# A change to a kernel

A Trainium2 kernel in raw Bass. Each change is traced through the code before it is run; then its result is given, and at the end why.

## The inputs

From the reference program:

~~~python
D_MODEL = 1024
BATCH = 1
SEQ = 2048
DEPTH = 1
CHUNK = 64
N_META = 16
HEAD_DIM = 64
A_HEADS = 8
A_KV_HEADS = 2
A_WINDOW = 128
A_WINDOW_CHUNKS = A_WINDOW // CHUNK
B_HEADS = 8
B_KV_RANK = 128
IDX_HEADS = 8
IDX_DIM = 64
TOPK_MAX = 256
B_Q_BLOCK = 64
D_FF = -(-8 * D_MODEL // (3 * 256)) * 256
DEEPNORM_ALPHA = (2 * DEPTH) ** 0.25
DEEPNORM_BETA = (8 * DEPTH) ** -0.25
A_Q = A_HEADS * HEAD_DIM
A_KV = A_KV_HEADS * HEAD_DIM
B_Q = B_HEADS * HEAD_DIM
IN_COLS = (A_Q, A_KV, A_KV, B_Q, B_KV_RANK, IDX_HEADS * IDX_DIM, IDX_DIM, IDX_HEADS, 2 * D_MODEL)
IN_WIDTH = sum(IN_COLS)
kernel_name = "hybrid_swa_sink_dsa_gated_deepnorm"
_drawn_inputs = setup_inputs
def setup_inputs(seed: int = 0) -> dict:
    key = jax.random.key(seed)
    ks = jax.random.split(key, 24)
    def nrm(k, shape, scale):
        return jax.random.normal(k, shape, jnp.float32) * scale
    beta = DEEPNORM_BETA
    return {
        "x": nrm(ks[0], (BATCH, SEQ, D_MODEL), 1.0),
        "meta_tokens": nrm(ks[1], (N_META, D_MODEL), 1.0),
        "ln0_g": 1.0 + nrm(ks[2], (D_MODEL,), 0.02),
        "ln0_b": nrm(ks[3], (D_MODEL,), 0.02),
        "w_in": nrm(ks[4], (DEPTH, D_MODEL, IN_WIDTH), D_MODEL ** -0.5),
        "b_gate": nrm(ks[5], (DEPTH, 2 * D_MODEL), 0.02),
        "kv_norm_g": 1.0 + nrm(ks[6], (DEPTH, B_KV_RANK), 0.02),
        "w_uk": nrm(ks[7], (DEPTH, B_HEADS, B_KV_RANK, HEAD_DIM), B_KV_RANK ** -0.5),
        "w_uv": nrm(ks[8], (DEPTH, B_HEADS, B_KV_RANK, HEAD_DIM), B_KV_RANK ** -0.5),
        "k_idx_g": 1.0 + nrm(ks[9], (DEPTH, IDX_DIM), 0.02),
        "k_idx_b": nrm(ks[10], (DEPTH, IDX_DIM), 0.02),
        "sinks": nrm(ks[11], (DEPTH, A_HEADS), 0.5),
        "w_o_a": nrm(ks[12], (DEPTH, A_Q, D_MODEL), A_Q ** -0.5 * beta),
        "w_o_b": nrm(ks[13], (DEPTH, B_Q, D_MODEL), B_Q ** -0.5 * beta),
        "w_out": nrm(ks[14], (DEPTH, D_MODEL, D_MODEL), D_MODEL ** -0.5 * beta),
        "ln1_g": 1.0 + nrm(ks[15], (DEPTH, D_MODEL), 0.02),
        "ln1_b": nrm(ks[16], (DEPTH, D_MODEL), 0.02),
        "w_ff_gate": nrm(ks[17], (DEPTH, D_MODEL, D_FF), D_MODEL ** -0.5),
        "w_ff_up": nrm(ks[18], (DEPTH, D_MODEL, D_FF), D_MODEL ** -0.5),
        "w_ff_down": nrm(ks[19], (DEPTH, D_FF, D_MODEL), D_FF ** -0.5 * beta),
        "ln2_g": 1.0 + nrm(ks[20], (DEPTH, D_MODEL), 0.02),
        "ln2_b": nrm(ks[21], (DEPTH, D_MODEL), 0.02),
    }
def setup_inputs(seed=0):
    import zlib
    import numpy as np
    out = dict(_drawn_inputs(seed))
    spreads = {}
    factors = {'meta_tokens': 8.0,
     'b_gate': 8.0,
     'kv_norm_g': 8.0,
     'k_idx_g': 5.134,
     'k_idx_b': 6.364,
     'sinks': 8.0,
     'ln1_g': 2.748,
     'ln1_b': 2.729,
     'ln2_g': 2.953,
     'ln2_b': 2.749}
    for name, (base, spread) in spreads.items():
        noise = np.random.default_rng([zlib.crc32(name.encode()), seed]).standard_normal(out[name].shape)
        drawn = base * np.exp(spread * noise) if base else spread * noise
        out[name] = __import__('jax').numpy.asarray(drawn.astype(out[name].dtype))
    for name, factor in factors.items():
        out[name] = (out[name] * factor).astype(out[name].dtype)
    return out
~~~

## The kernel

This version passes the check below. Parts that the changes do not touch are left out, as marked.

~~~python
from contextlib import ExitStack
import concourse.bass as bass
from concourse import mybir
ALU = mybir.AluOpType
ACT = mybir.ActivationFunctionType
AX = mybir.AxisListType.X
F32 = mybir.dt.float32
F32R = mybir.dt.float32r
I32 = mybir.dt.int32
BF16 = mybir.dt.bfloat16
P = 128
D = 1024
KT = D // P
SEQ = 2048
META = 16
L = SEQ + META
CHUNK = 64
HEADS = 8
# ... lines 19 to 27 left out
LP = L + PAD
# ... lines 29 to 34 left out
WIN = 2 * CHUNK + CHUNK
WA = META + WIN
TINY, TOP = 2.0 ** -126, 3e38
MANTISSA = 23
EXPONENTS = [64, 32, 16, 8, 4, 2, 1]
ROUNDS = len(EXPONENTS) + 1 + MANTISSA
TILES = SEQ // P
STEPS = TILES * HEADS
# ... lines 43 to 50 stand in the diff
OWN_SEARCHES = 3
PRODUCTS = ["A11", "A12", "S2", "S1", "S3", "A22", "S4"]
DOWN = ["A11", "A12", "S2", "S1", "S3", "S4", "A22"]
CELL, NPASS, RING, LEAD = 4 * GROUP, 2, 4, 3
def f32(ap):
    return ap.bitcast(F32)
class Scope(ExitStack):
    def __init__(self, nc, tag):
        super().__init__()
        self.nc, self.tag, self.all_sems = nc, tag, []
    def sb(self, name, shape, dt=F32):
        return self.enter_context(self.nc.sbuf_tensor(f"{self.tag}_{name}", shape, dt))
    def ps(self, name, shape):
        return self.enter_context(self.nc.psum_tensor(f"{self.tag}_{name}", shape, F32))
    def sem(self, name):
        self.all_sems.append(self.enter_context(self.nc.semaphore(f"{self.tag}_{name}")))
        return self.all_sems[-1]
    def sems(self, name, n=2):
        return [self.sem(f"{name}{i}") for i in range(n)]
# ... lines 70 to 78 left out
def width(t):
    return META + P * (t + 1)
# ... lines 81 to 89 left out
def piece_steps():
    def columns(n):
        m, (t, h), q = n + IDX_AHEAD, divmod(n, HEADS), (n + HEADS) // (2 * HEADS)
        index = width(m // HEADS) + 200 if 0 <= m < STEPS else 0
        tally = 2 * width(2 * q + 2) + 3200 if 0 <= q < LATE - 1 else 0
        chosen = [1, 2, 1, 2, 1, 1, 1, 0][h] * width(t + 1) if 0 < t < 2 * LATE - 1 else 0
# ... lines 96 to 114 left out
UNITS, LOADS = unit_order()
LAST_OF_LOAD = {k: max(u for u, x in enumerate(UNITS) if x[2] == k) for k in range(len(LOADS))}
LAST_OF_GROUP = {g: max(u for u, x in enumerate(UNITS) if x[1] == g) for g in range(NG)}
PIECE_STEPS = piece_steps()
def pieces_in(n):
    return [divmod(p, KT) for p in PIECE_STEPS.get(n, [])]
def units_in(n):
# ... lines 122 to 128 stand in the diff
        ident = s.sb("ident", [P, P])
        raw = [s.sb(f"raw{u}", [P, KT, P]) for u in range(2)]
        first_hi, first_lo = s.sb("first_hi", [P, KT, P], F32R), s.sb("first_lo", [P, KT, P], F32R)
        id_ready = s.sem("id_ready")
        first_loaded = s.sems("first_loaded")
        of_units = (s.sems("w_loaded"), s.sem("hi_ready"), s.sem("lo_ready"), s.sem("acc_ready"), s.sem("acc_copied"), s.sems("stored", 3), s.sems("h_loaded"),
                    s.sem("g_loaded"), s.sem("key_loaded"), s.sem("nat_ready"), s.sem("square_ready"), s.sem("var_ready"), s.sem("rstd_ready"),
# ... lines 136 to 142 stand in the diff
        with Scope(nc, "ln") as a:
            xt = [a.sb(f"x{u}", [P, D]) for u in range(2)]
            spare = [late_score[1][:, c // 2, c % 2 * D:c % 2 * D + D] for c in range(4)] + [late_score[0][:, c, 0:D] for c in range(2)]
            raws = [t[:, :, :] for t in raw] + [t.rearrange("p (k c) -> p k c", k=KT) for t in spare]
            hm_hi, hm_lo = a.sb("hm_hi", [P, KT, META], F32R), a.sb("hm_lo", [P, KT, META], F32R)
            held_hi = [a.sb(f"held_hi{c}", [P, KT, P], F32R) for c in range(len(FIRST_CHUNKS))]
            held_lo = [a.sb(f"held_lo{c}", [P, KT, P], F32R) for c in range(len(FIRST_CHUNKS))]
# ... lines 150 to 156 left out
            part = [late_score[0][:, c, D:D + GROUP] for c in range(2)] + [wuk_t[:, :, :].rearrange("p j c -> p (j c)")]
# ... lines 158 to 161 left out
            x_loaded, w_loaded = a.sems("x_loaded"), a.sems("w_loaded", len(FIRST_CHUNKS))
            var_ready, rstd_ready, centered, scaled, h_ready = a.sem("var_ready"), a.sem("rstd_ready"), a.sem("centered"), a.sem("scaled"), a.sem("h_ready")
            h_stored = a.sems("h_stored", 3)
# ... lines 165 to 167 left out
            part_stored, kept_stored = a.sems("part_stored", 3), a.sems("kept_stored")
            next_hi_ready, next_lo_ready = of_units[1], of_units[2]
            TOKENS = [(META + P * i, P, P * i) for i in range(TILES)] + [(0, META, None)]
# ... lines 171 to 174 left out
            def split_of(tiles, meta, i):
                return tiles[i // TPG % 2][:, :, i % TPG * P:i % TPG * P + P] if i < TILES else meta[:, :, :]
            def sums_behind(i):
                return [2 * (i - TPG), 2 * (i - TPG) + 1] if TPG <= i < TILES else []
# ... lines 179 to 184 left out
            with nc.Block() as block:
                @block.sync
                def _(sp):
                    def load(i):
# ... lines 189 to 191 left out
                        sp.dma_start(xt[i % 2][0:n, :], meta_tokens if r is None else x[0, r:r + P, :]).then_inc(x_loaded[i % 2], 16)
                    def store(i):
                        col, n, r = TOKENS[i]
                        sp.wait_ge(h_ready, i + 1)
                        sp.dma_start(h0[col:col + n, :], hb[i % 3][0:n, :]).then_inc(h_stored[i % 3], 16)
                    def store_sum(k):
# ... lines 198 to 200 left out
                        sp.dma_start(proj[row:row + P, col:col + width_of(g)], part[k % 3][:, 0:width_of(g)]).then_inc(part_stored[k % 3], 16)
                    def keep(g):
                        sp.wait_ge(lo_ready, ready_at(g))
                        sp.dma_start(h_kept[g, 0], f32(h_hi[g][:, :, :]).rearrange("p k c -> p (k c)")).then_inc(kept_stored[g], 16)
                        sp.dma_start(h_kept[g, 1], f32(h_lo[g][:, :, :]).rearrange("p k c -> p (k c)")).then_inc(kept_stored[g], 16)
                    load(0)
                    sp.dma_start(gain[:, :], ln0_g.rearrange("(a d) -> a d", a=1).to_broadcast([P, D])).then_inc(gb_loaded, 16)
                    load(1)
                    sp.dma_start(shift[:, :], ln0_b.rearrange("(a d) -> a d", a=1).to_broadcast([P, D])).then_inc(gb_loaded, 16)
                    sp.wait_ge(zero_ready, 1)
                    sp.dma_start(proj[R_KA:R_KA + P, 0:PAD], zeros[:, 0:PAD]).then_inc(zero_stored, 16)
                    for half_cols in range(2):
                        sp.dma_start(v_nat[0:PAD, half_cols * 64:half_cols * 64 + 64], zeros[0:PAD, 0:PAD]).then_inc(zero_stored, 16)
# ... lines 214 to 367 left out
            done_with = a.all_sems
        with Scope(nc, "se") as a:
# ... lines 370 to 384 left out
            w_idx = a.sb("w_idx", [P, TILES, HEADS])
            query_key = a.sb("query_key", [P, L])
            dist = a.sb("dist", [P, L])
            score = late_score
            ints = score[1][:, 0, :].bitcast(I32)
# ... lines 390 to 397 left out
            above, left = a.sb("above", [P, 2]), a.sb("left", [P, 2])
            powers, steps = a.sb("powers", [P, MANTISSA]), a.sb("steps", [P, 2, MANTISSA])
            eights = a.sb("eights", [P, 3, 8])
            half = a.sb("half", [P, 2])
            acc = [a.ps(f"acc{u}", [P, GROUP]) for u in range(2)]
            nat, back = a.ps("nat", [P, 512]), a.ps("back", [P, 512])
            big_i = [a.ps(f"big_i{u}", [P, 1024]) for u in range(2)]
# ... lines 405 to 411 stand in the diff
                many = 1 if width(t) < 400 else max(2, len(blocks(t)))
                size = -(-width(t) // many // META) * META
                return [(a, min(size, width(t) - a)) for a in range(0, width(t), size)]
            idx_at = {item: i for i, item in enumerate((m, b) for m in range(STEPS) for b in range(len(cuts(m // HEADS))))}
            def index_blocks(m):
                return len(cuts(m // HEADS)) if 0 <= m < STEPS else 0
            def handed(q):
                return max(0, q - 1 - OWN_SEARCHES)
            def search_a(n, half):
                q, at = divmod(n + HEADS, 2 * HEADS)
                return (q + 1, 2 * at - 1 + half) if 0 <= q < LATE - 1 else (None, None)
            def search_b(n, half):
                q, at = divmod(n, 2 * HEADS)
                return (q + 1, 2 * at - 1 + half) if 0 <= q < LATE - 1 else (None, None)
            def selected(n):
                t, h = divmod(n, HEADS)
                return (t + 1, h) if 0 < t < 2 * LATE - 1 else (None, None)
            def score_of(t):
                return score[t // 2 % 2][:, t % 2, 0:width(t)]
            def one(tile, c):
                return tile[:, c:c + 1]
            def measured(n):
                if n < HEADS:
                    return {-15: 0, -10: 1}.get(n)
                return n // HEADS + 1 if n % HEADS == 6 and n // HEADS + 1 < 2 * LATE else None
            def flat(tile):
                return tile[:, :, :].rearrange("p k c -> p (k c)")
            with nc.Block() as block:
                @block.sync
                def _(sp):
                    sp.dma_start(wi_all, proj[R_WI:R_WI + HEADS, PAD + META:LP]).then_inc(wi_loaded, 16)
                    sp.dma_start(wuk.rearrange("r (h d) -> r h d", h=HEADS), w_uk[0].rearrange("h r d -> r h d")).then_inc(wi_loaded, 16)
                    sp.dma_start(bias_rows[:, :], b_gate[0].rearrange("(c p) -> c p", p=P)).then_inc(wi_loaded, 16)
                    sp.dma_start(cg[:, :], kv_norm_g.to_broadcast([P, P])).then_inc(g_loaded, 16)
                    sp.dma_start(kg[:, :], k_idx_g.to_broadcast([P, DH])).then_inc(g_loaded, 16)
                    sp.dma_start(kb[:, :], k_idx_b.to_broadcast([P, DH])).then_inc(g_loaded, 16)
                    def load_keys(j):
# ... lines 449 to 451 left out
                        for dst, r, rows in ((cin, R_CB, P), (kin, R_KI, DH), (vin, R_VA, P)):
                            sp.dma_start(dst[0:rows, 0:n], proj[r:r + rows, first + PAD:first + PAD + n]).then_inc(key_loaded, 16)
# ... lines 454 to 456 left out
                    def load_group(g):
                        sp.wait_ge(acc_ready, LAST_OF_GROUP[g + 2] + 1)
                        sp.dma_start(f32(flat(h_hi[g])), h_kept[g, 0]).then_inc(h_loaded[g], 16)
                        sp.dma_start(f32(flat(h_lo[g])), h_kept[g, 1]).then_inc(h_loaded[g], 16)
                    def load_qi(t):
# ... lines 462 to 464 left out
                        for half in range(2):
                            sp.dma_start(qi[half * DH:half * DH + DH, :, :],
                                         proj[R_QI:R_QI + 512, cols].rearrange("(h d) c -> d h c", d=DH)).then_inc(qi_loaded, 16)
                    def store_row(u):
# ... lines 469 to 471 left out
                        sp.dma_start(proj[chunk * P:chunk * P + P, col:col + GROUP], row[u % 3][:, :]).then_inc(stored[u % 3], 16)
# ... lines 473 to 477 left out
                    def store_natural(j):
                        first, n = KEY_TILES[j]
                        sp.wait_ge(square_ready, j + 1)
                        sp.dma_start(v_nat[first + PAD:first + PAD + n, :], vn[0:n, :]).then_inc(v_stored, 16)
                        sp.wait_ge(norm_ready, j + 1)
                        sp.dma_start(c_nat_kept[first:first + n, :], cn[j % 2][0:n, :]).then_inc(n_stored[j % 2], 16)
                    def store_distances(t):
                        sp.wait_ge(dist_ready, t + 1)
                        sp.dma_start(dist_kept[t, :, 0:width(t)], dist[:, 0:width(t)]).then_inc(dist_stored, 16)
# ... lines 487 to 490 left out
                    for n in range(FIRST_STEP, LAST_STEP + 1):
                        m = n + IDX_AHEAD
                        for u in units_in(n):
# ... lines 494 to 499 left out
                                store_row(u - 1)
                            if u < NK:
                                store_natural(u)
                            if 3 <= u < NK + 3:
                                store_keys(u - 3)
                            for r in range(2):
                                if u == LAST_OF_GROUP[r + 2]:
# ... lines 507 to 512 stand in the diff
                        if measured(n - 1) is not None:
                            store_distances(measured(n - 1))
                    store_row(len(UNITS) - 1)
                    for v in range(3):
                        sp.wait_ge(stored[v], 16 * len(range(v, len(UNITS), 3)))
                    sp.wait_ge(v_stored, 16 * NK)
                    for u in range(2):
                        sp.wait_ge(n_stored[u], 16 * len(range(u, NK, 2)))
                        sp.wait_ge(c_stored[u], 32 * len(range(u, NK, 2)))
                    sp.wait_ge(dist_stored, 16 * 2 * LATE)
                @block.gpsimd
                def _(pool):
# ... lines 525 to 551 left out
                    def orient(q, c):
# ... lines 553 to 565 left out
                        pool.sem_inc(sign_ready[c], 1)
                        pool.sem_inc(cand_ready[c], 1)
                    def judge(q, c, r):
# ... lines 569 to 571 left out
                        if r < len(EXPONENTS):
# ... lines 573 to 575 left out
                            pool.tensor_scalar(one(cand, c), one(step, c), down, one(cand, c), ALU.add, ALU.mult).then_inc(cand_ready[c], 1)
                        elif r == len(EXPONENTS):
# ... lines 578 to 586 left out
                            pool.tensor_tensor(one(cand, c), one(cand, c), steps[:, c, 0:1], ALU.add).then_inc(cand_ready[c], 1)
# ... lines 588 to 593 left out
                        else:
# ... lines 595 to 597 left out
                            if i < MANTISSA - 1:
                                pool.tensor_tensor(one(cand, c), one(base, c), one(step, c), ALU.add).then_inc(cand_ready[c], 1)
# ... lines 600 to 605 left out
                    def settle_a(q):
# ... lines 607 to 609 left out
                        pool.sem_inc(kth_ready[0], 1)
                    def settle_first(q):
# ... lines 612 to 614 left out
                        pool.tensor_tensor(fix_cand[:, :], one(kth, 1), steps[:, 1, MANTISSA - 1:MANTISSA], ALU.subtract).then_inc(fix_ready, 1)
# ... lines 616 to 618 left out
                    def settle_second(q):
                        pool.wait_ge(fix_counted, q)
# ... lines 621 to 624 left out
                        pool.tensor_tensor(one(kth, 1), one(kth, 1), one(sign, 1), ALU.mult).then_inc(kth_ready[1], 1)
# ... lines 626 to 634 left out
                    def part_b(n, half):
                        q, r = search_b(n, half)
                        if n > 0 and n % (2 * HEADS) == 0 and half == 0 and n // (2 * HEADS) < LATE:
# ... lines 638 to 646 left out
                    for n in range(FIRST_STEP, LAST_STEP + 1):
# ... lines 648 to 659 left out
                        if m >= 0 and m % HEADS == 4 and m // HEADS + 1 < TILES:
                            low_index(m // HEADS + 1)
                @block.tensor
                def _(pe):
# ... lines 664 to 713 left out
                    def turn_constants():
# ... lines 715 to 717 left out
                        for t in range(TILES):
# ... lines 719 to 734 left out
                def _(act):
# ... lines 736 to 778 left out
                    def orient(q):
                        t = 2 * q + 1
                        act.wait_ge(idx_done, t + 1)
                        if q > 1:
                            act.wait_ge(fix_ready, q - 1)
                        act.activation(junk_s[:, 0:width(t)], score_of(t), ACT.Sign, accum_out=one(count, 1)).then_inc(count_ready[1], 1)
                    def flip(q):
                        t = 2 * q + 1
                        act.wait_ge(sign_ready[1], q)
                        act.activation(score_of(t), score_of(t), ACT.Identity, scale=one(sign, 1))
                        act.drain()
                    def tally(q, r):
                        t, i = 2 * q + 1, r - len(EXPONENTS) - 1
                        if i <= 0:
                            act.wait_ge(cand_ready[1], (len(EXPONENTS) + 2) * (q - 1) + r + 1)
# ... lines 794 to 810 left out
                    act.activation(w_idx[:, :, :], back[:, 0:TILES * HEADS].rearrange("p (t h) -> p t h", h=HEADS), ACT.Copy,
# ... lines 812 to 814 left out
                    for j in range(HEADS // 2):
                        act.activation(wuk_t[:, j, :], nat[:, j * P:j * P + P], ACT.Copy, scale=neg_scale[:, j:j + 1])
# ... lines 817 to 819 left out
                    for n in range(FIRST_STEP, LAST_STEP + 1):
# ... lines 821 to 838 left out
                        if m >= 0 and m % HEADS == 3 and m // HEADS + 1 < TILES:
# ... lines 840 to 843 left out
                def _(dve):
# ... lines 845 to 868 left out
                    def low_keys(j):
                        first, n = KEY_TILES[j]
                        dve.wait_ge(key_hi, j + 1)
                        dve.tensor_tensor(cl[j % 2][:, 0:n], back[:, 0:n], f32(ch[j % 2][:, 0:n]), ALU.subtract)
                        dve.tensor_tensor(ki_lo[:, first:first + n], back[:, P:P + n], f32(ki_hi[:, first:first + n]), ALU.subtract).then_inc(key_lo, 1)
                    def sum_index(m, b):
                        t, h = divmod(m, HEADS)
# ... lines 876 to 881 stand in the diff
                        else:
                            dve.scalar_tensor_tensor(out=out, in0=rel[i % RELS][:, 0:wb], scalar=w_idx[:, t, h:h + 1], in1=out,
                                                     op0=ALU.mult, op1=ALU.add).then_inc(rel_free, 1)
                        dve.drain()
                    def hide(t):
                        dve.memset(score_of(t)[0:DH, width(t) - CHUNK:width(t)], -BIG)
                        dve.drain()
                        dve.sem_inc(idx_done, 1)
                    def orient(q):
                        if handed(q):
                            dve.wait_ge(kth_ready[0], handed(q))
                        dve.tensor_scalar(junk_v[:, 0:width(2 * q)], score_of(2 * q), 0.0, None, ALU.is_ge, ALU.add, accum_out=one(count, 0)).then_inc(count_ready[0], 1)
                    def flip(q):
                        dve.wait_ge(sign_ready[0], q)
# ... lines 896 to 927 left out
                    def tally(q, r):
                        t, own = 2 * q, q <= OWN_SEARCHES
                        if not own or r == 0:
                            dve.wait_ge(cand_ready[0], q + (ROUNDS - 1) * handed(q) + r)
# ... lines 932 to 938 left out
                    def tally_fix(q):
                        t = 2 * q + 1
                        dve.wait_ge(fix_ready, q)
                        dve.tensor_scalar(greater[:, 0:width(t)], score_of(t), fix_cand[:, :], None, ALU.is_ge, ALU.add,
                                          accum_out=fix_count[:, :]).then_inc(fix_counted, 1)
                    def restore(t):
                        c, x = t % 2, score_of(t)
                        if c:
                            dve.wait_ge(kth_ready[1], t // 2)
                        elif t // 2 > OWN_SEARCHES:
                            dve.wait_ge(kth_ready[0], handed(t // 2) + 1)
# ... lines 950 to 1015 left out
                    def distances(t):
                        w = width(t)
                        if t:
                            dve.wait_ge(dist_stored, 16 * t)
# ... lines 1020 to 1025 left out
                        dve.sem_inc(dist_ready, 1)
# ... lines 1027 to 1043 left out
                    for n in range(FIRST_STEP, LAST_STEP + 1):
# ... lines 1045 to 1060 left out
                        for b in range(index_blocks(m))[1:]:
                            sum_index(m, b)
                        if index_blocks(m) and m % HEADS == HEADS - 1:
                            hide(m // HEADS)
                        if t:
                            select(t, at, 1)
                        if n == -15:
                            first_pair()
# ... lines 1069 to 1075 stand in the diff
        c_nat = s.sb("c_nat", [P, 17 * P])
        wuv = s.sb("wuv", [P, HEADS, DH])
        qa, qb = s.sb("qa", [P, HEADS // 2, P]), s.sb("qb", [P, HEADS // 2, P])
        v_win = s.sb("v_win", [WH, 2, P])
        ql_hi, ql_lo = [s.sb(f"ql_hi{u}", [P, HEADS, P], F32R) for u in range(2)], [s.sb(f"ql_lo{u}", [P, HEADS, P], F32R) for u in range(2)]
        p_t = [s.sb(f"p_t{u}", [P, 4, P]) for u in range(PT)]
        ctx_t = s.sb("ctx_t", [P, HEADS, P])
        o_nat = [s.sb(f"o_nat{b}", [P, HEADS * DH]) for b in range(2)]
# ... lines 1084 to 1100 left out
        greater, equal = s.sb("greater", [P, L], BF16), s.sb("equal", [P, L], BF16)
        junk_v, junk_s = s.sb("junk_v", [P, L], BF16), s.sb("junk_s", [P, L], BF16)
        undo = s.sb("undo", [P, 4])
        count, wanted, sign = s.sb("count", [P, 2]), s.sb("wanted", [P, 2]), s.sb("sign", [P, 2])
        step, base, cand = s.sb("step", [P, 2]), s.sb("base", [P, 2]), s.sb("cand", [P, 2])
        kth, fix_count, fix_cand = s.sb("kth", [P, 4]), s.sb("fix_count", [P, 1]), s.sb("fix_cand", [P, 1])
        limit, verdict = s.sb("limit", [P, 1]), s.sb("verdict", [P, 1])
# ... lines 1108 to 1113 stand in the diff
        id_ready, const_ready, w_loaded, c_loaded = s.sem("id_ready"), s.sem("const_ready"), s.sem("w_loaded"), s.sems("c_loaded")
        iota_ready, iota_used = s.sem("iota_ready"), s.sem("iota_used")
        qa_loaded, qb_loaded, v_loaded, dist_loaded = s.sem("qa_loaded"), s.sem("qb_loaded"), s.sem("v_loaded"), s.sems("dist_loaded")
        q_scaled = s.sem("q_scaled")
        count_ready, sign_ready, cand_ready, kth_ready = s.sems("count_ready"), s.sems("sign_ready"), s.sems("cand_ready"), s.sems("kth_ready")
        fix_ready, fix_counted = s.sem("fix_ready"), s.sem("fix_counted")
        log_ready, log_free, u_ready, p_ready = s.sem("log_ready"), s.sem("log_free"), s.sem("u_ready"), s.sem("p_ready")
        turn_ready, turn_free, pt_free = s.sems("turn_ready"), s.sems("turn_free"), s.sems("pt_free", PT)
# ... lines 1122 to 1127 stand in the diff
            return [keys_of[a:a + 4] for a in range(0, len(keys_of), 4)]
        def transposed_in(n):
            t, h = divmod(n, HEADS)
            latents = [("latent", n, f) for f in range(len(fours(t)))]
            cut = (len(latents) + 1) // 2
            first, second = latents[:cut], latents[cut:]
            if h in (2, 4) and t:
# ... lines 1135 to 1155 left out
        turn_order += [("out", TILES - 1, 0), ("out", TILES - 1, 1)]
        turn_at = {item: divmod(i, 2)[::-1] for i, item in enumerate(turn_order)}
        pt_at = {item: divmod(i, PT)[::-1] for i, item in enumerate(x for x in turn_order if x[0] != "out")}
        log_at = {item: i for i, item in enumerate(log_order)}
        misc_order = [("absorbed", 0, 0), ("absorbed", 0, 1)]
        for t in range(TILES):
            misc_order += [("product_b", t - 1)] * (t > 0) + [("absorbed", t + 1, 0), ("absorbed", t + 1, 1)] * (t + 1 < TILES)
            misc_order.append(("product_a", t))
# ... lines 1164 to 1170 stand in the diff
                    return q, n - first - 1
            return None, None
        def nth(q, many):
            return (q - LATE) * many
        def k_of(c, q):
            return 2 * (q % 2) + c
        def one(tile, c):
# ... lines 1178 to 1180 left out
        with nc.Block() as block:
            @block.sync
            def _(sp):
                cols = slice(PAD + META, PAD + META + P)
                sp.dma_start(qb[:, :, :], proj[R_QB:R_QB + 512, cols].rearrange("(j p) c -> p j c", p=P)).then_inc(qb_loaded, 16)
                sp.dma_start(wuv[:, :, :], w_uv[0].rearrange("h r d -> r h d")).then_inc(w_loaded, 16)
                sp.dma_start(sink_u[:, :], sinks.to_broadcast([P, HEADS])).then_inc(w_loaded, 16)
                for half in range(2):
                    sp.dma_start(k_win[half * DH:half * DH + DH, :, 0:META],
                                 proj[R_KA:R_KA + P, PAD:PAD + META].rearrange("(k d) c -> d k c", d=DH)).then_inc(w_loaded, 16)
                sp.dma_start(v_win[0:META, 0, :], v_nat[PAD:PAD + META, :]).then_inc(w_loaded, 16)
# ... lines 1192 to 1198 left out
                def load_distances(t):
                    if t >= 2:
                        sp.wait_ge(log_free, log_at["log", HEADS * (t - 1) - 1, len(blocks(t - 2)) - 1] + 1)
                    sp.dma_start(dist[t % 2][:, 0:width(t)], dist_kept[t, :, 0:width(t)]).then_inc(dist_loaded[t % 2], 16)
                def load_qb(t):
                    sp.wait_ge(misc_ready, misc_at["absorbed", t - 1, 1] + 1)
                    cols = slice(t * P + PAD + META, t * P + PAD + META + P)
                    sp.dma_start(qb[:, :, :], proj[R_QB:R_QB + 512, cols].rearrange("(j p) c -> p j c", p=P)).then_inc(qb_loaded, 16)
                def load_window(t):
# ... lines 1208 to 1211 left out
                    sp.dma_start(qa[:, :, :], proj[R_QA:R_QA + 512, cols].rearrange("(j p) c -> p j c", p=P)).then_inc(qa_loaded, 16)
                    for half in range(2):
                        sp.dma_start(k_win[half * DH:half * DH + DH, :, META:WA],
                                     proj[R_KA:R_KA + P, w0:w0 + WIN].rearrange("(k d) c -> d k c", d=DH)).then_inc(qa_loaded, 16)
                def load_values(t):
# ... lines 1217 to 1219 left out
                    sp.dma_start(v_win[META:WH, 0, :], v_nat[w0:w0 + WH - META, :]).then_inc(v_loaded, 16)
                    sp.dma_start(v_win[:, 1, :], v_nat[w0 + WH - META:w0 + WH - META + WH, :]).then_inc(v_loaded, 16)
                def store(branch, t):
                    sp.wait_ge(out_ready, 2 * t + branch + 1)
                    sp.dma_start(attn[branch * 512:branch * 512 + 512, t * P:t * P + P].rearrange("(j p) c -> p j c", p=P),
                                 o_t[branch][:, :, :]).then_inc(attn_stored, 16)
                load_distances(0)
# ... lines 1227 to 1232 stand in the diff
                            sp.sem_clear(sem)
                    load_qb(t + 1)
                    if 0 < t < 2 * LATE - 1:
                        load_distances(t + 1)
                    load_window(t + 1)
                    if t:
                        store(0, t - 1)
                        store(1, t - 1)
                    load_values(t + 1)
                store(0, TILES - 2)
                store(1, TILES - 2)
                store(0, TILES - 1)
                store(1, TILES - 1)
                sp.wait_ge(attn_stored, 32 * TILES)
            @block.gpsimd
            def _(pool):
# ... lines 1249 to 1283 left out
                def orient(q, c):
# ... lines 1285 to 1297 left out
                    pool.sem_inc(sign_ready[c], 1)
                    pool.sem_inc(cand_ready[c], 1)
                def judge(q, c, r):
# ... lines 1301 to 1303 left out
                    if r < len(EXPONENTS):
# ... lines 1305 to 1307 left out
                        pool.tensor_scalar(one(cand, c), one(step, c), down, one(cand, c), ALU.add, ALU.mult).then_inc(cand_ready[c], 1)
                    elif r == len(EXPONENTS):
# ... lines 1310 to 1318 left out
                        pool.tensor_tensor(one(cand, c), one(cand, c), steps[:, c, 0:1], ALU.add).then_inc(cand_ready[c], 1)
# ... lines 1320 to 1325 left out
                    else:
# ... lines 1327 to 1329 left out
                        if i < MANTISSA - 1:
                            pool.tensor_tensor(one(cand, c), one(base, c), one(step, c), ALU.add).then_inc(cand_ready[c], 1)
# ... lines 1332 to 1337 left out
                def settle_a(q):
# ... lines 1339 to 1341 left out
                    pool.sem_inc(kth_ready[0], 1)
                def settle_first(q):
# ... lines 1344 to 1346 left out
                    pool.tensor_tensor(fix_cand[:, :], one(kth, k_of(1, q)), steps[:, 1, MANTISSA - 1:MANTISSA], ALU.subtract).then_inc(fix_ready, 1)
# ... lines 1348 to 1350 left out
                def settle_second(q):
                    pool.wait_ge(fix_counted, 1 + nth(q, 1))
# ... lines 1353 to 1356 left out
                    pool.tensor_tensor(one(kth, k_of(1, q)), one(kth, k_of(1, q)), one(sign, 1), ALU.mult).then_inc(kth_ready[1], 1)
# ... lines 1358 to 1372 left out
                for n in range(STEPS):
# ... lines 1374 to 1380 left out
                    if h == 4 and t + 1 < TILES:
# ... lines 1382 to 1385 left out
                divisor_b(TILES - 1)
                divide(0, TILES - 1, rden_a)
                divide(1, TILES - 1, rden_b)
            @block.tensor
            def _(pe):
                def absorb(t, n):
# ... lines 1392 to 1396 left out
                    for j in range(HEADS // 2):
                        last = pe.matmul(misc[:, j * P:j * P + P], wuk_t[r, j, :], qb[r, j, :], start=True, stop=True)
# ... lines 1399 to 1423 left out
                def transpose(item):
                    u, k = turn_at[item]
                    kind, n, f = item
                    if kind == "window":
# ... lines 1428 to 1432 left out
                    if kind == "window":
# ... lines 1434 to 1440 left out
                def weigh(item):
                    u, k = turn_at[item]
                    v, _ = pt_at[item]
                    kind, n, f = item
                    if kind == "window" and f == 0:
                        pe.wait_ge(misc_free, misc_at["product_a", n])
                        pe.wait_ge(v_loaded, 32 * (n + 1))
                    if kind == "latent" and f == 0:
# ... lines 1449 to 1451 left out
                    if kind == "window":
# ... lines 1453 to 1462 left out
                    if kind == "window" and f == 3:
# ... lines 1464 to 1486 left out
                for n in range(STEPS):
# ... lines 1488 to 1519 left out
                    if h in (2, 3) and t + 1 < TILES:
# ... lines 1521 to 1527 left out
                transpose_output(0, TILES - 1)
                expand(TILES - 1)
                transpose_output(1, TILES - 1)
            @block.scalar
            def _(act):
# ... lines 1533 to 1549 left out
                def evacuate(item):
                    u, k = turn_at[item]
                    v, kv = pt_at[item]
                    kind, n, f = item
                    four = fours(n // HEADS)[f] if kind == "latent" else [(0, WH)] * 4
# ... lines 1555 to 1569 left out
                    act.sem_inc(misc_free, 1)
                def store(branch, t):
                    u, k = turn_at["out", t, branch]
                    act.wait_ge(turn_ready[u], k + 1)
                    if t:
                        act.wait_ge(attn_stored, 32 * t)
                    act.activation(o_t[branch][:, :, :], turn[u][:, :].rearrange("p (j q) -> p j q", j=4), ACT.Copy).then_inc(turn_free[u], 1)
                    act.drain()
# ... lines 1578 to 1583 stand in the diff
                    act.wait_ge(sign_ready[1], 1 + nth(q, 1))
                    act.activation(late(t), late(t), ACT.Identity, scale=one(sign, 1))
                    act.drain()
                def tally(q, r):
                    t, i = 2 * q + 1, r - len(EXPONENTS) - 1
                    if i <= 0:
                        act.wait_ge(cand_ready[1], r + 1 + nth(q, len(EXPONENTS) + 2))
                    else:
# ... lines 1592 to 1610 left out
                for n in range(STEPS):
# ... lines 1612 to 1621 left out
                    if h in (3, 4) and t + 1 < TILES:
# ... lines 1623 to 1634 left out
                evacuate_product(0, TILES - 1)
                evacuate_context(STEPS - 1)
                store(0, TILES - 1)
                evacuate_product(1, TILES - 1)
                store(1, TILES - 1)
            @block.vector
            def _(dve):
                def latent(n, b):
# ... lines 1643 to 1652 left out
                    if h == 0 and b == 0 and t < 2 * LATE:
# ... lines 1654 to 1690 left out
                def restore(t):
                    c, x = t % 2, late(t)
                    dve.wait_ge(kth_ready[c], 1 + nth(t // 2, 1))
# ... lines 1694 to 1736 left out
                        mask(t)
                def distances(t):
                    w, d = width(t), dist[t % 2]
                    dve.scalar_tensor_tensor(out=d[:, 0:w], in0=query_key[:, 0:w], scalar=float(P * t), in1=equal[:, 0:w], op0=ALU.add, op1=ALU.max)
                    dve.drain()
                    dve.scalar_tensor_tensor(out=d[:, w - P:w], in0=query_key[:, w - P:w], scalar=float(-P * t), in1=d[:, w - P:w],
                                             op0=ALU.subtract, op1=ALU.max, reverse0=True)
# ... lines 1744 to 1749 stand in the diff
                    dve.tensor_scalar(late(2 * q), late(2 * q), one(sign, 0), None, ALU.mult)
                    dve.drain()
                def tally(q, r):
                    t = 2 * q
                    dve.wait_ge(cand_ready[0], r + 1 + nth(q, ROUNDS))
                    dve.tensor_scalar(junk_v[:, 0:width(t)], late(t), one(cand, 0), None, ALU.is_ge, ALU.add,
                                      accum_out=one(count, 0)).then_inc(count_ready[0], 1)
                def tally_fix(q):
                    t = 2 * q + 1
                    dve.wait_ge(fix_ready, 1 + nth(q, 1))
                    dve.tensor_scalar(junk_v[:, 0:width(t)], late(t), fix_cand[:, :], None, ALU.is_ge, ALU.add,
                                      accum_out=fix_count[:, :]).then_inc(fix_counted, 1)
                def search(n):
# ... lines 1763 to 1771 left out
                    if t + 1 >= 2 * LATE and t + 1 < TILES:
# ... lines 1773 to 1796 left out
                for n in range(STEPS):
                    t, h = divmod(n, HEADS)
                    if h == 6 and 2 * LATE <= t + 1 < TILES:
# ... lines 1800 to 1812 left out
                    if h in (3, 4) and t + 1 < TILES:
                        low_absorbed(t + 1, h - 3)
                    search(n)
def mix_and_ffn(nc, proj, attn, h0, h1_turned_d, h1_nat, comb, f_kept, down_comb, w_o_a, w_o_b, w_out, ln1_g, ln1_b, w_gate, w_up, w_down,
                ln2_g, ln2_b, out, outer):
    with Scope(nc, "ff") as s:
# ... lines 1819 to 1861 left out
        w_o_loaded = s.sems("w_o_loaded", KT // 2)
        w_loaded, hi_ready, lo_ready, w_used = s.sems("w_loaded"), s.sems("hi_ready"), s.sems("lo_ready"), s.sems("w_used")
        att_loaded, att_hi_ready, att_lo_ready, h0_loaded = s.sems("att_loaded"), s.sem("att_hi_ready"), s.sem("att_lo_ready"), s.sem("h0_loaded")
        gates_loaded, gates_used = s.sems("gates_loaded"), s.sems("gates_used")
        mix_ready, mix_hi_ready, mix_lo_ready = s.sem("mix_ready"), s.sem("mix_hi_ready"), s.sem("mix_lo_ready")
        pair_free = s.sems("pair_free", TPG)
# ... lines 1868 to 1870 left out
        job_loaded, job_done, job_stored = s.sems("job_loaded"), s.sem("job_done"), s.sems("job_stored")
        h_loaded, h_hi_ready, h_lo_ready = s.sems("h_loaded"), s.sem("h_hi_ready"), s.sem("h_lo_ready")
        raw_loaded, sum_ready, f_hi_ready, f_lo_ready = s.sems("raw_loaded", 3), s.sems("sum_ready"), s.sem("f_hi_ready"), s.sem("f_lo_ready")
        product_ready, snapped, corner_ready, silu_ready, feat_ready = (s.sem("product_ready"), s.sem("snapped"), s.sem("corner_ready"),
                                                                        s.sem("silu_ready"), s.sem("feat_ready"))
        feat_stored = s.sems("feat_stored", 3)
        fsum_ready, fsum_stored = s.sem("fsum_ready"), s.sems("fsum_stored", 4)
        fq_loaded, b_loaded, resid_loaded = s.sems("fq_loaded", 5), s.sems("b_loaded", RING), s.sems("resid_loaded")
# ... lines 1879 to 1909 left out
        after = NI * (NQ - 1)
# ... lines 1911 to 1919 left out
        JOBS = [("h", 0, k) for k in range(TPG)] + list((H_JOBS | W_JOBS).values())
# ... lines 1921 to 1949 left out
        with nc.Block() as block:
            @block.sync
            def _(sp):
# ... lines 1953 to 1956 left out
                def load_gates(g, n):
# ... lines 1958 to 1962 left out
                    for b in range(2):
                        row = n * P + R_GATE + b * D
                        sp.dma_start(gates[u][:, b, :], proj[row:row + P, g * GROUP + PAD + META:(g + 1) * GROUP + PAD + META]).then_inc(gates_loaded[u], 16)
# ... lines 1966 to 1976 left out
                def load_job(i):
                    kind, p, k = JOBS[i]
# ... lines 1979 to 1991 left out
                    for u in range(2):
                        if kind == "h":
# ... lines 1994 to 1997 left out
                def store_job(i):
                    kind, p, k = JOBS[i]
                    src = job_m[i % 2] if i < TPG else job_f
                    to = comb[p] if kind == "h" else down_comb
# ... lines 2002 to 2243 left out
            def _(act):
# ... lines 2245 to 2286 left out
                def load_att(g):
                    if g:
                        act.wait_ge(att_lo_ready, KT * g)
                    for e in range(2):
                        act.dma_start(att[:, 4 * e:4 * e + 4, :], attn[e * 512:e * 512 + 512, g * GROUP:(g + 1) * GROUP].rearrange("(k p) c -> p k c", p=P)).then_inc(att_loaded[e], 16)
                def load_h0(g):
                    if g >= 2:
                        act.wait_ge(nat_stored, 16 * (g - 1))
                    act.dma_start(resid[g % 2], h0[g * GROUP + META:(g + 1) * GROUP + META, :].rearrange("(a p) d -> p a d", p=P)).then_inc(h0_loaded, 16)
# ... lines 2296 to 2828 left out
                for d in range(D_STEPS):
                    down(d)
def build(nc, x, meta_tokens, ln0_g, ln0_b, w_in, b_gate, kv_norm_g, w_uk, w_uv, k_idx_g, k_idx_b, sinks, w_o_a, w_o_b,
          w_out, ln1_g, ln1_b, w_ff_gate, w_ff_up, w_ff_down, ln2_g, ln2_b, out, phases=4):
    h0 = nc.dram_tensor("h0", (L, D), F32, kind="Internal").ap()
    proj = nc.dram_tensor("proj", (4096, LP), F32, kind="Internal").ap()
    v_nat = nc.dram_tensor("v_nat", (LP, P), F32, kind="Internal").ap()
    attn = nc.dram_tensor("attn", (D, SEQ), F32, kind="Internal").ap()
# ... lines 2837 to 2842 stand in the diff
        with Scope(nc, "late") as s:
# ... lines 2844 to 2852 stand in the diff
            comb = nc.dram_tensor("comb", (NPASS, 4, P, 4, GROUP), F32, kind="Internal").ap()
            f_kept = nc.dram_tensor("f_kept", (NPASS, len(PRODUCTS), P, FT // 2, GROUP), F32, kind="Internal").ap()
            down_comb = nc.dram_tensor("down_comb", (4, P, FT // 2, GROUP), F32, kind="Internal").ap()
            mix_and_ffn(nc, proj, attn, h0, h1_turned, h1_nat, comb, f_kept, down_comb, w_o_a[0], w_o_b[0], w_out[0], ln1_g, ln1_b,
                        w_ff_gate[0], w_ff_up[0], w_ff_down[0], ln2_g, ln2_b, out, outer)
_INS = ["x", "meta_tokens", "ln0_g", "ln0_b", "w_in", "b_gate", "kv_norm_g", "w_uk", "w_uv", "k_idx_g", "k_idx_b", "sinks",
        "w_o_a", "w_o_b", "w_out", "ln1_g", "ln1_b", "w_ff_gate", "w_ff_up", "w_ff_down", "ln2_g", "ln2_b"]
def kernel(**inputs):
# ... lines 2861 to 2865 left out
    for name in _INS:
        a = np.ascontiguousarray(inputs[name])
        arrays[f"in_{name}"] = a
        args.append(nc.dram_tensor(f"in_{name}", a.shape, mybir.dt.from_np(a.dtype), kind="ExternalInput").ap())
    args.append(nc.dram_tensor("out_0", (1, SEQ, D), F32, kind="ExternalOutput").ap())
# ... lines 2871 to 2873 left out
~~~

## The check

Each version is built for the chip and then run in the instruction-level simulator with its race detector on. The run must end, and the outputs must be finite and agree with the reference within bounds. A version can fail by a data race, a semaphore race, a deadlock, NaN or inf, wrong values, a read of memory that it has not written, or a refusal by the build. The simulator fills memory that was never written with NaN and refuses most reads of bytes that still belong to an earlier tile.

## Change 1, to the kernel above

~~~diff
--- before.py
+++ after.py
@@ -43,8 +43,8 @@
 WH = WA // 2
 PT = 4
 IDX_AHEAD = 4 * HEADS
-LATE = TILES // 2 - 2
-LATE_STEPS = {LATE: 37, LATE + 1: 71}
+LATE = TILES // 2 - 3
+LATE_STEPS = {LATE: 3, LATE + 1: 37, LATE + 2: 71}
 FIRST_STEP, LAST_STEP = -IDX_AHEAD - 7, max(HEADS * (2 * LATE - 2) + 10, STEPS - IDX_AHEAD + 1)
 RELOAD_STEPS = 1
 WIDEST, RELS = 976, 3
@@ -122,7 +122,7 @@
     return [u for u, c in pieces_in(n) if c == KT - 1]
 def units_behind(n, lag):
     return units_in(n - lag) if n - lag < -IDX_AHEAD else units_in(n - lag - 1) if n - lag > -IDX_AHEAD else []
-def project_and_select(nc, x, meta_tokens, ln0_g, ln0_b, w_in, b_gate, kv_norm_g, k_idx_g, k_idx_b, h0, proj, v_nat, h_kept, c_kept, dist_kept, late_score, w_uk, wuk_t):
+def project_and_select(nc, x, meta_tokens, ln0_g, ln0_b, w_in, b_gate, kv_norm_g, k_idx_g, k_idx_b, h0, proj, v_nat, h_kept, c_kept, dist_kept, late_score, late_kept, w_uk, wuk_t):
     c_nat_kept, c_hi_kept, c_lo_kept = c_kept
     with Scope(nc, "pj") as s:
         h_hi, h_lo = [s.sb(f"h_hi{u}", [P, KT, GROUP], F32R) for u in range(2)], [s.sb(f"h_lo{u}", [P, KT, GROUP], F32R) for u in range(2)]
@@ -136,7 +136,7 @@
                     s.sem("norm_ready"), s.sem("back_ready"), s.sem("key_hi"), s.sem("key_lo"), s.sem("v_stored"), s.sems("n_stored"), s.sems("c_stored"))
         of_search = (s.sem("iota_ready"), s.sem("scale_ready"), s.sem("wi_loaded"), s.sem("wi_ready"), s.sem("widx_ready"), s.sem("qi_loaded"), s.sem("qi_hi"), s.sem("qi_lo"),
                      s.sem("idx_ready"), s.sem("rel_ready"), s.sem("rel_free"), s.sem("idx_done"), s.sems("count_ready"), s.sems("sign_ready"),
-                     s.sems("cand_ready"), s.sems("kth_ready"), s.sem("fix_ready"), s.sem("fix_counted"), s.sem("dist_ready"), s.sem("dist_stored"))
+                     s.sem("late_stored"), s.sems("cand_ready"), s.sems("kth_ready"), s.sem("fix_ready"), s.sem("fix_counted"), s.sem("dist_ready"), s.sem("dist_stored"))
         def columns(chunk):
             first = chunk * P if chunk < SPLIT_CHUNKS else chunk * P - (R_GATE - GATE_COL)
             return w_in[0].rearrange("(k p) c -> p k c", p=P)[:, :, first:first + P]
@@ -405,7 +405,7 @@
             (w_loaded, hi_ready, lo_ready, acc_ready, acc_copied, stored, h_loaded, g_loaded, key_loaded, nat_ready, square_ready, var_ready,
              rstd_ready, norm_ready, back_ready, key_hi, key_lo, v_stored, n_stored, c_stored) = of_units
             (iota_ready, scale_ready, wi_loaded, wi_ready, widx_ready, qi_loaded, qi_hi, qi_lo, idx_ready, rel_ready, rel_free, idx_done, count_ready,
-             sign_ready, cand_ready, kth_ready, fix_ready, fix_counted, dist_ready, dist_stored) = of_search
+             sign_ready, late_stored, cand_ready, kth_ready, fix_ready, fix_counted, dist_ready, dist_stored) = of_search
             KEY_TILES = [(j, min(P, L - j)) for j in range(0, L, P)]
             NK = len(KEY_TILES)
             def cuts(t):
@@ -507,6 +507,10 @@
                                     load_group(r)
                         if m >= 0 and m % HEADS == 5 and m // HEADS + 2 < TILES:
                             load_qi(m // HEADS + 2)
+                        if m == HEADS * (2 * LATE + 2) + 4:
+                            sp.wait_ge(idx_done, 2 * LATE + 2)
+                            for c in range(2):
+                                sp.dma_start(late_kept[:, c, 0:width(2 * LATE + c)], score[LATE % 2][:, c, 0:width(2 * LATE + c)]).then_inc(late_stored, 16)
                         if n == STEPS // 2:
                             for sem in done_with:
                                 sp.sem_clear(sem)
@@ -876,6 +880,8 @@
                         i = idx_at[m, b]
                         a0, wb = cuts(t)[b]
                         out = score_of(t)[:, a0:a0 + wb]
+                        if (t, h, b) == (2 * LATE + 4, 0, 0):
+                            dve.wait_ge(late_stored, 32)
                         dve.wait_ge(rel_ready, i + 1)
                         if h == 0:
                             dve.tensor_scalar(out, rel[i % RELS][:, 0:wb], w_idx[:, t, h:h + 1], None, ALU.mult).then_inc(rel_free, 1)
@@ -1069,7 +1075,7 @@
                         if measured(n) is not None and n < 0:
                             distances(measured(n))
     return s.all_sems
-def attention(nc, proj, v_nat, wuk_t, w_uv, sinks, attn, c_kept, dist_kept, score, done_with):
+def attention(nc, proj, v_nat, wuk_t, w_uv, sinks, attn, c_kept, dist_kept, score, late_kept, done_with):
     c_nat_kept, c_hi_kept, c_lo_kept = c_kept
     with Scope(nc, "at") as s:
         ident = s.sb("ident", [P, P])
@@ -1108,6 +1114,7 @@
         above, left = s.sb("above", [P, 2]), s.sb("left", [P, 2])
         powers, steps = s.sb("powers", [P, MANTISSA]), s.sb("steps", [P, 2, MANTISSA])
         u_a = s.sb("u_a", [P, HEADS, WA])
+        late_pair = s.sb("late_pair", [P, 2, width(2 * LATE + 1)])
         big_l = [s.ps(f"big_l{u}", [P, 1024]) for u in range(2)]
         turn = [s.ps(f"turn{u}", [P, 512]) for u in range(2)]
         misc, ctx = s.ps("misc", [P, 512]), s.ps("ctx", [P, 4, P])
@@ -1122,6 +1129,7 @@
         ql_hi_ready = s.sem("ql_hi_ready")
         misc_ready, misc_free, ctx_free = s.sem("misc_ready"), s.sem("misc_free"), s.sem("ctx_free")
         sink_used = s.sem("sink_used")
+        late_loaded = s.sem("late_loaded")
         stats_a, exp_a, raw_ready, o_ready, out_ready, attn_stored = s.sem("stats_a"), s.sem("exp_a"), s.sem("raw_ready"), s.sem("o_ready"), s.sem("out_ready"), s.sem("attn_stored")
         def fours(t):
             keys_of = [(a, min(P, width(t) - a)) for a in range(0, width(t), P)]
@@ -1164,7 +1172,7 @@
         misc_order.append(("product_b", TILES - 1))
         misc_at = {item: i for i, item in enumerate(misc_order)}
         def late(t):
-            return score[t // 2 % 2][:, t % 2, 0:width(t)]
+            return (late_pair if t // 2 == LATE else score[t // 2 % 2])[:, t % 2, 0:width(t)]
         def late_round(n):
             for q, first in LATE_STEPS.items():
                 if first <= n <= first + ROUNDS + 2:
@@ -1227,6 +1235,8 @@
                 load_distances(1)
                 load_window(0)
                 load_values(0)
+                for c in range(2):
+                    sp.dma_start(late_pair[:, c, 0:width(2 * LATE + c)], late_kept[:, c, 0:width(2 * LATE + c)]).then_inc(late_loaded, 16)
                 for t in range(TILES - 1):
                     if t == 1:
                         for sem in done_with:
@@ -1578,6 +1588,8 @@
                     act.sem_inc(out_ready, 1)
                 def orient(q):
                     t = 2 * q + 1
+                    if q == LATE:
+                        act.wait_ge(late_loaded, 32)
                     act.activation(junk_s[:, 0:width(t)], late(t), ACT.Sign, accum_out=one(count, 1)).then_inc(count_ready[1], 1)
                 def flip(q):
                     t = 2 * q + 1
@@ -1744,6 +1756,8 @@
                     dve.drain()
                 def orient(q):
                     t = 2 * q
+                    if q == LATE:
+                        dve.wait_ge(late_loaded, 32)
                     dve.tensor_scalar(junk_v[:, 0:width(t)], late(t), 0.0, None, ALU.is_ge, ALU.add, accum_out=one(count, 0)).then_inc(count_ready[0], 1)
                 def flip(q):
                     dve.wait_ge(sign_ready[0], 1 + nth(q, 1))
@@ -2837,6 +2851,7 @@
     h_kept = nc.dram_tensor("h_kept", (2, 2, P, KT * GROUP), F32, kind="Internal").ap()
     c_kept = (nc.dram_tensor("c_nat_kept", (L, P), F32, kind="Internal").ap(), nc.dram_tensor("c_hi_kept", (P, L), F32, kind="Internal").ap(),
               nc.dram_tensor("c_lo_kept", (P, L), F32, kind="Internal").ap())
+    late_kept = nc.dram_tensor("late_kept", (P, 2, width(2 * LATE + 1)), F32, kind="Internal").ap()
     dist_kept = nc.dram_tensor("dist_kept", (TILES, P, L), F32, kind="Internal").ap()
     with Scope(nc, "out") as outer:
         outer.sems("stored", TPG + 1)
@@ -2844,9 +2859,9 @@
             late_score = [s.sb("score0", [P, 2, L - 2 * P]), s.sb("score1", [P, 2, L])]
             wuk_t = s.sb("wuk_t", [P, HEADS // 2, P])
             done_with = project_and_select(nc, x, meta_tokens, ln0_g, ln0_b, w_in, b_gate, kv_norm_g, k_idx_g, k_idx_b, h0, proj, v_nat, h_kept, c_kept, dist_kept,
-                                          late_score, w_uk, wuk_t)
+                                          late_score, late_kept, w_uk, wuk_t)
             if phases > 2:
-                attention(nc, proj, v_nat, wuk_t, w_uv, sinks, attn, c_kept, dist_kept, late_score, done_with)
+                attention(nc, proj, v_nat, wuk_t, w_uv, sinks, attn, c_kept, dist_kept, late_score, late_kept, done_with)
         if phases > 3:
             h1_turned = nc.dram_tensor("h1_turned", (NG, P, KT, GROUP), F32, kind="Internal").ap()
             h1_nat = nc.dram_tensor("h1_nat", (NG, P, TPG * D), F32, kind="Internal").ap()
~~~

### Trace

1. The hunks, in order.
 - Constants: `LATE` 6 becomes 5 (`TILES` = 16); `LATE_STEPS` gains a third search, giving {5: 3, 6: 37, 7: 71}.
 - `project_and_select` gains `late_kept`; `of_search` gains semaphore `late_stored` after `sign_ready`, and its unpacking likewise.
 - SP, selection phase: at `m == HEADS * (2 * LATE + 2) + 4`, two DMAs from `score[LATE % 2]` to `late_kept`.
 - VectorE `sum_index`: a wait on `late_stored` at (t, h, b) = (14, 0, 0).
 - `attention` gains `late_kept`, SBUF `late_pair` [128, 2, 1552] and semaphore `late_loaded`; `late(t)` picks `late_pair` for pair 5.
 - SP, attention: two loads into `late_pair`; ScalarE and VectorE `orient` wait for 32 when `q == LATE`.
 - `build` declares DRAM `late_kept` (128, 2, 1552) and passes it on.

2. Tuple order. `of_search` holds `... count_ready, sign_ready, late_stored, cand_ready ...`. The unpacking reads `count_ready, sign_ready, late_stored, cand_ready, kth_ready`. Positions match, so no semaphore is misnamed.

3. Does the early phase shrink consistently? `search_a` and `search_b` use `0 <= q < LATE - 1`, so q + 1 runs 1..4. `selected` uses `0 < t < 2 * LATE - 1`, so tiles 2..9. The settle test `n // (2 * HEADS) < LATE` fires at n = 16, 32, 48, 64 for pairs 1..4. LAST_STEP = max(8·8+10, 97) = 97, as before. `handed(4)` = 0, and `restore(8)` waits `kth_ready[0]` for `handed(4) + 1` = 1, the one handed pair. The counts close.

4. Distances. `measured` yields tiles 0, 1 at n = -15, -10 and then n//8+1 at n = 14, 22, ..., 70, that is 2..9: ten stores. `sp.wait_ge(dist_stored, 16 * 2 * LATE)` is 160, which matches. In attention, `load_distances(t + 1)` with `0 < t < 9` loads 2..9 beyond the first two, and `2 * LATE <= t + 1` computes from tile 10. No tile is missed or doubled.

5. Can pair 5 be overwritten before it is saved? Its slot is `score[5 % 2]` = `score1`. Pair 6 goes to `score0`, pair 7 (tiles 14, 15) to `score1`. Tile 14's first write is (14, 0, 0), m = 112, n = 80, and there `dve.wait_ge(late_stored, 32)` stands before it. Two DMAs of 16 each give 32, and 32 requires both to be complete, which agrees with the Trainium skill's DMA page (the full count means all data landed). Tile 15 and later heads follow on the same engine. Closed by that wait.

6. Is pair 5 complete when saved? SP acts at m = 100, n = 68, inside -39..97. `sp.wait_ge(idx_done, 12)` requires `hide(0)` to `hide(11)`. `hide` does memset, drain, then `sem_inc`, so the last masked columns are written. hide(11) comes at m = 95, n = 63. Widths copied are 1424 and 1552; `late_kept` has 1552 columns. Closed.

7. Could this form a cycle? SP's new wait at n = 68 needs VectorE only through n = 63. VectorE at n = 80 needs the DMA issued at n = 68. The printed SP load of `qi` for tile 14 is at m = 101, after the store and not needed by VectorE at n = 63. No cycle shows on printed lines.

8. Do the other early slots stay safe? Tile 12 takes `score0[:, 0]` from n = 64 and tile 8 is selected at n = 56..63. Tile 13 takes `score0[:, 1]` from n = 72 and tile 9 is selected at n = 64..71. VectorE does both the selection and the overwrite, with explicit drains between, the write later in its stream.

9. Reading `late_kept` back. The store completed before VectorE passed n = 80 of the earlier block; the loads stand in the next block. The loads are issued by SP before its `for t` loop. `load_distances(0)` and `(1)` skip their wait because `t >= 2` fails. Both `load_values(0)` and `load_window(0)` have hidden lines; the printed part shows plain loads. VectorE and ScalarE each wait 32 in `orient(5)`, before `flip`, `tally`, `restore` touch `late(10)` or `late(11)`. The first writers after that are `flip` on tile 10 by VectorE and on tile 11 by ScalarE, in separate columns. No read comes first.

10. Round spacing. ROUNDS = 7 + 1 + 23 = 31, so a search lasts from first to first + 33: 3..36, 37..70, 71..104. No step falls in two searches. `nth(q, many)` = (q - 5)·many gives 0, 1, 2 sets, so cand, sign, kth and fix thresholds continue for three pairs. `late` falls back to `score` for 6 and 7: widths 1808 in `score0` and 2064 in `score1` fit.

11. Do three pairs break the two-parity storage? `k_of(c, q)` = 2·(q % 2) + c, so pairs 5 and 7 share columns 2, 3 of `kth`, and pair 6 has 0, 1. Pair 5 is selected around t + 1 = 10 and 11, n = 72..87. Pair 7's settle comes near n = 102, after pool has judged counts that VectorE issued beyond n = 87. So `kth` closes. `undo` [P, 4] has the same width; its writer is left out. If it were written in `orient(7)` near n = 72, `restore(11)` would see pair 7's signs. In the early phase `restore(2q+1)` falls in the tile where pair q+1's c = 1 `orient` runs, so a copy made there would already collide with two columns; a copy at settle fits the design, but the lines are hidden and this stays a residual risk.

12. Search scratch at n = 3. `junk_v`, `junk_s`, `count`, `cand` are used from n = 3 instead of 37. `equal` is read by `distances` only from tile 10 on. The pool constants `powers` are written on hidden lines; nothing printed places them after n = 3.

13. Space. `late_pair` takes 2·1552·4 = 12,416 bytes per partition. Printed attention tensors with the score pair and `wuk_t` come to roughly 105 KB, and seventeen lines of declarations are left out, so the total cannot be formed. Two more semaphores against the 256 on the core, of which some are reserved, cannot be totalled either.

14. Clears. `late_stored` is in `s.all_sems`, which SP clears at t == 1 of attention; its only wait lies in the finished block. `late_loaded` belongs to the new scope and is not among those cleared.

15. Operands. `late_pair` is fp32 SBUF, used by VectorE, ScalarE and DMA only, on 128 partitions with unit step. Legal.

16. Weighing. No printed line yields a fault. The riskiest new access is tile 14's overwrite of `score1`, closed by `dve.wait_ge(late_stored, 32)`; next is the first read of `late_pair`, closed by the `late_loaded` waits. Residual risks are SBUF space and the hidden writer of `undo`. The forecast is a pass.

Verdict before the run: it passes the check (chance of passing: 77 in 100).

### Result

The version passed the check.

## Why change 1 passed

A near version produced NaN or inf:

~~~text
NonfiniteError: late_score1 has 16384 nan elements, 4.123711340206185%
~~~

From that version to this one:

~~~diff
--- before.py
+++ after.py
@@ -510,5 +510,6 @@
                         if m == HEADS * (2 * LATE + 2) + 4:
                             sp.wait_ge(idx_done, 2 * LATE + 2)
-                            sp.dma_start(late_kept, score[LATE % 2][:, :, 0:width(2 * LATE + 1)]).then_inc(late_stored, 16)
+                            for c in range(2):
+                                sp.dma_start(late_kept[:, c, 0:width(2 * LATE + c)], score[LATE % 2][:, c, 0:width(2 * LATE + c)]).then_inc(late_stored, 16)
                         if n == STEPS // 2:
                             for sem in done_with:
@@ -881,5 +882,5 @@
                         out = score_of(t)[:, a0:a0 + wb]
                         if (t, h, b) == (2 * LATE + 4, 0, 0):
-                            dve.wait_ge(late_stored, 16)
+                            dve.wait_ge(late_stored, 32)
                         dve.wait_ge(rel_ready, i + 1)
                         if h == 0:
@@ -1235,5 +1236,6 @@
                 load_window(0)
                 load_values(0)
-                sp.dma_start(late_pair[:, :, :], late_kept).then_inc(late_loaded, 16)
+                for c in range(2):
+                    sp.dma_start(late_pair[:, c, 0:width(2 * LATE + c)], late_kept[:, c, 0:width(2 * LATE + c)]).then_inc(late_loaded, 16)
                 for t in range(TILES - 1):
                     if t == 1:
@@ -1588,5 +1590,5 @@
                     t = 2 * q + 1
                     if q == LATE:
-                        act.wait_ge(late_loaded, 16)
+                        act.wait_ge(late_loaded, 32)
                     act.activation(junk_s[:, 0:width(t)], late(t), ACT.Sign, accum_out=one(count, 1)).then_inc(count_ready[1], 1)
                 def flip(q):
@@ -1756,5 +1758,5 @@
                     t = 2 * q
                     if q == LATE:
-                        dve.wait_ge(late_loaded, 16)
+                        dve.wait_ge(late_loaded, 32)
                     dve.tensor_scalar(junk_v[:, 0:width(t)], late(t), 0.0, None, ALU.is_ge, ALU.add, accum_out=one(count, 0)).then_inc(count_ready[0], 1)
                 def flip(q):
~~~

The easiest place to break was the copy of pair 5 out of `score1`. Its two tiles differ in width: `width(10)` is 1424 and `width(11)` is 1552. `score_of(t)` cuts each plane at its own `width(t)`, and `hide(t)` masks up to that edge, so tile 10's scores end at column 1424 of plane 0.

The near version copied `score[LATE % 2][:, :, 0:width(2 * LATE + 1)]`, 1552 columns of both planes. Columns 1424 to 1551 of plane 0 are 128 columns on 128 partitions: 16384 elements. The copied view holds 128 × 2 × 1552 = 397312, and 16384 of that is 4.1237 %, as the message says. That these columns were the NaN follows from the counts. Why they held NaN, likely from an earlier use such as the int32 view `ints`, is not printed.

In the passing version `score[LATE % 2][:, c, 0:width(2 * LATE + c)]` copies only each tile's own scores. The load back uses the same widths, and `late(t)` reads only `0:width(t)`. The extra DMA raises each count to 32, and the waits ask for 32.

The message reports NaN elements in `late_score1` and does not name the instruction; that the read is this DMA follows from the counts, and the widths come from the code. A run on a chip: not run.

The trace in hindsight. The forecast was right. Step 6 decided it: it set `idx_done` at 12 and "Widths copied are 1424 and 1552", which are the ranges the tiles fill. It did not ask what lay beyond column 1424 of plane 0, and step 16 ranked tile 14's overwrite as riskiest, so the near version's fault was closed without being named.

Step 11 (`undo`) and step 13 (space) rested on left-out lines, as did step 12 for `powers`, and step 9 partly for the loads. The pass settles, for the simulator and the build, that the kernel fits and that `undo` does no visible harm. It does not show where `undo` is written.

To carry over. When a change saves a pair of buffers whose filled widths differ, compare each copied range with the columns its own tile wrote, and recount the waits if the copy is split into several DMAs.
